# A change to a kernel

A Trainium2 kernel in raw Bass. Each change is traced through the code before it is run; then its result is given, and at the end why.

## The inputs

From the reference program:

~~~python
D_MODEL = 1024
BATCH = 1
SEQ = 512
DEPTH = 1
N_HEADS = 16
HEAD_DIM = 64
N_KV = 4
HPG = N_HEADS // N_KV
ATTN_DIM = N_HEADS * HEAD_DIM
KV_DIM = N_KV * HEAD_DIM
CMP_BLOCK = 32
CMP_STRIDE = 16
CMP_HIDDEN = 256
SEL_BLOCK = 64
N_SEL = 16
WINDOW = 512
Q_BLOCK = 128
FORCE_BONUS = 1e4
LRU_WIDTH = 1024
LRU_BLOCKS = 16
LRU_BW = LRU_WIDTH // LRU_BLOCKS
CONV_W = 4
LRU_C = 8.0
D_FF = -(-8 * D_MODEL // 768) * 256
IN_DIM = ATTN_DIM + 6 * KV_DIM + 3 * N_HEADS + 2 * LRU_WIDTH + 2 * D_MODEL
EPS = 1e-6
DEPTH_2 = 2
CHUNK = 64
QBLK = 128
POOL_WIDTH = D_MODEL
POOL_GROUPS = 4
POOL_GROUP = POOL_WIDTH // POOL_GROUPS
POOL_WINDOWS = (2, 4, 8, 16)
DIFF_QK_DIM = 128
DIFF_V_DIM = 2 * DIFF_QK_DIM
DIFF_HEADS = D_MODEL // DIFF_V_DIM
DIFF_QK_WIDTH = DIFF_HEADS * 2 * DIFF_QK_DIM
DIFF_V_WIDTH = DIFF_HEADS * DIFF_V_DIM
ROT_DIM = DIFF_QK_DIM // 4
ROPE_THETA = 500000.0
N_BRANCHES = 2
IN_WIDTH = POOL_WIDTH + 2 * DIFF_QK_WIDTH + DIFF_V_WIDTH + N_BRANCHES * D_MODEL
def setup_inputs(seed=0):
    out = dict(first_inputs(seed))
    for name, value in second_inputs(seed + 1).items():
        if name != "x":
            out[name + "_2"] = value
    return out
def setup_inputs(seed=0):
    import zlib
    import numpy as np
    out = dict(_drawn_inputs(seed))
    spreads = {}
    factors = {'norm1_g': 4.325,
     'q_norm_g': 8.0,
     'k_norm_g': 8.0,
     'cmp_pos_k': 8.0,
     'cmp_b1_k': 8.0,
     'cmp_b2_k': 21.795,
     'cmp_b1_v': 23.353,
     'cmp_b2_v': 8.0,
     'lru_ba': 8.0,
     'lru_bi': 8.0,
     'norm2_g': 3.099,
     'norm1_g_2': 2.991,
     'q_norm_g_2': 7.037,
     'k_norm_g_2': 6.734,
     'lam_k1_2': 3.096,
     'subln_g_2': 35.154,
     'pool_scale_2': 5.596,
     'norm2_g_2': 3.45}
    for name, (base, spread) in spreads.items():
        noise = np.random.default_rng([zlib.crc32(name.encode()), seed]).standard_normal(out[name].shape)
        drawn = base * np.exp(spread * noise) if base else spread * noise
        out[name] = __import__('jax').numpy.asarray(drawn.astype(out[name].dtype))
    for name, factor in factors.items():
        out[name] = (out[name] * factor).astype(out[name].dtype)
    return out
~~~

## The kernel

This version passes the check below. Parts that the changes do not touch are left out, as marked.

~~~python
from contextlib import ExitStack
import numpy as np
import concourse.bass as bass
from concourse import mybir
F32 = mybir.dt.float32
F32R = mybir.dt.float32r
ALU = mybir.AluOpType
ACT = mybir.ActivationFunctionType
AX = mybir.AxisListType
P = 128
T = 512
TT = T // P
D = 1024
KT = D // P
# ... lines 15 to 82 left out
    at = CONST["edge"].start
# ... lines 84 to 91 left out
class Steps:
    def __init__(self, sem, names):
        self.sem, self.names = sem, {x: i for i, x in enumerate(names)}
    def at(self, n, name=None):
        return n * len(self.names) + (len(self.names) if name is None else self.names[name] + 1)
# ... lines 97 to 108 left out
def build(nc, a, out):
    with ExitStack() as ctx:
# ... lines 111 to 159 left out
        qz = pl(2, 2, T, dt=F32R)
# ... lines 161 to 235 left out
        psA = pb("psA", 2, T)
        psS = pb("psS", 2, T)
# ... lines 238 to 277 left out
        qi_act = steps("query_hi", ["head0", "head1"])
        q_pe = steps("query_sums", ["sum"])
# ... lines 280 to 282 left out
        us_pe = steps("unit_scores", ["s0", "s1", "s2", "s3"])
        um_dve = steps("unit_maxima", ["max0", "max1", "max2", "max3", "neg"])
        ue_act = steps("unit_exps", ["e0", "e1", "e2", "e3"])
        ug_dve = steps("unit_gates", ["rec", "gate"])
        up_dve1 = steps("unit_probabilities", ["k0", "k1", "k2", "k3"])
        ut_pe = steps("unit_transposed", ["all"])
# ... lines 289 to 292 left out
        cm_dve = steps("compressed_maxima", ["add", "max", "sub"])
# ... lines 294 to 306 left out
        lr_dve = steps("lru_vector", ["tap0", "tap1", "tap2", "tap3", "lo", "w0", "w1", "one", "rec", "ratio",
                                      "ix", "b", "scan", "out", "out_lo"])
# ... lines 309 to 353 left out
        def _(sp):
            def load(c, s, parts, dst=None, settle=False):
# ... lines 356 to 360 left out
                for lo, hi, src in parts:
                    sp.dma_start(slot[:, lo:hi, :] if dst is None else dst(slot, lo), src).then_inc(wload[s], 16)
# ... lines 363 to 457 left out
        def _(pool):
# ... lines 459 to 474 left out
            def bias_of(n, hd, c=False):
                h = CONST["slope"].start + n + 8 * hd
                dst, name = (cbias, "cdist") if c else (bias, "dist")
                dist = con[:, CONST[name]]
                nc.gpsimd.tensor_tensor(dst[:, hd, :], dist, con[:, h:h + 1].broadcast_to(list(dist.shape)), ALU.mult).then_inc(b_pool.sem, 1)
            def query_lo(n):
                pool.wait_ge(b_pool.sem, b_pool.at(n, "head1" if n == 0 else "compressed1"))
                for hd in range(2):
                    rows = slice(hd * HD, (hd + 1) * HD)
                    pool.wait_ge(qi_act.sem, qi_act.at(n, f"head{hd}"))
                    nc.gpsimd.tensor_tensor(qz[rows, hd, 1, :], h_t[rows, :], hi_f(qz[rows, hd, 0, :]), ALU.subtract).then_inc(ql_pool.sem, 1)
                    pool.wait_ge(ql_pool.sem, ql_pool.at(n, f"lo{hd}"))
# ... lines 487 to 496 left out
            for n in range(8):
                if n < 6:
                    split_query(n + 2)
                if n < 7:
                    pool.wait_ge(um_dve.sem, um_dve.at(4 * n + 1, "max3"))
                    bias_of(n + 1, 0)
                    pool.wait_ge(cm_dve.sem, cm_dve.at(n, "add"))
                    bias_of(n + 1, 0, True)
                    bias_of(n + 1, 1, True)
                    query_lo(n + 1)
                    pool.wait_ge(um_dve.sem, um_dve.at(4 * n + 3, "max3"))
                    bias_of(n + 1, 1)
            with pool.Fori(C_LRU // RAW, C_ALL // RAW) as i:
                for s in range(RAW):
                    split(i * RAW + s, i, s)
        def tail_pe(pe, chunk, free, proj, norm, c0, t0, src, k, n, ff):
            with pe.Fori(0, 4) as i:
                for s in range(2):
                    proj(c0 + i * 2 + s, t0 + i * 2 + s, s, lambda h, kt: src[:, h, kt, :])
            norm(k, n + 7)
            with pe.Fori(0, FT) as i:
                for s in range(2):
                    proj(c0 + 8 + i * 2 + s, t0 + 8 + i * 2 + s, s)
            pe.wait_ge(ff_dve.sem, ff_dve.at(ff + FT - 1))
            settled(pe)
            c1, t1 = c0 + 8 + 2 * FT, t0 + 8 + 2 * FT
            with pe.Fori(0, 4) as i:
                for m in range(2):
                    free(t1 + i * 2 + m)
                    for q in range(3):
                        s = 3 * m + q
                        chunk(c1 + i * 6 + s, s, psA[:, m, :], lambda h, kt: hid[:, h, q * KT + kt, :],
                              min(KT, FT - q * KT), q == 0, q == 2)
            norm(k + 1, n + 15)
        def attention_pe(pe, free, three, compressed, compressed_norm):
            mm = nc.tensor.matmul
            def query(n, kts):
                if kts[0] == 0:
                    if n < 2:
                        pe.wait_ge(drained.sem, drained.at(T_CMP + n))
                    else:
                        free(T_Q + n)
                    if n:
                        pe.wait_ge(q_dve.sem, q_dve.at(n - 1, "newton"))
                    pe.wait_ge(wsplit.sem, wsplit.at(C_Q + n))
                for kt in kts:
                    i = three(psA[:, n % 2, :], lambda h: wsp[:, n % 2, h, kt, :], lambda h: xg[:, h, kt, :], kt == 0, kt == KT - 1, True)
                if kts[-1] == KT - 1:
# ... lines 545 to 550 stand in the diff
                if U % 4 == 0 and 0 in xs:
                    pe.wait_ge(ql_pool.sem, ql_pool.at(n))
                for x in xs:
# ... lines 554 to 561 stand in the diff
                    three(psS[:, x % 2, 0:w], lambda h: qz[:, hd, h, qt * P:(qt + 1) * P],
                          lambda h: kn[:, br, n // 4, h, 0:w], True, True).then_inc(us_pe.sem, 1)
            def transposes(U):
                if U:
                    pe.wait_ge(ul_dve.sem, ul_dve.at(U - 1))
                for qt in range(TT):
                    pe.wait_ge(up_dve1.sem, up_dve1.at(U, f"k{qt}"))
                    for kt in range(qt + 1):
                        to = PT_AT[kt] + (qt - kt) * P
                        i = nc.tensor.transpose(psT[:, to // T, to % T:to % T + P],
                                                Pm[:, U % 2, P_AT[qt] + kt * P:P_AT[qt] + (kt + 1) * P], ident)
                i.then_inc(ut_pe.sem, 1)
            def values(U):
                n, hd, br = U // 4, U % 4 // 2, U % 2
                if br == 0 and U:
                    pe.wait_ge(ol_dve.sem, ol_dve.at(U // 2 - 1))
                pe.wait_ge(ul_dve.sem, ul_dve.at(U))
                for kt in range(TT):
                    w = T - kt * P
                    i = three(psO[:, kt * P:T], lambda h: vtok[:, br, h, kt, n // 4 * P:(n // 4 + 1) * P],
                              lambda h: PT[:, h, PT_AT[kt]:PT_AT[kt] + w], br == 0 and kt == 0, False, True)
# ... lines 583 to 591 stand in the diff
                pe.wait_ge(cp_dve.sem, cp_dve.at(n))
                if n < 7:
                    pe.wait_ge(q_dve.sem, q_dve.at(n + 1, "newton"))
                for qt in range(TT):
                    i = nc.tensor.transpose(psA[0:HD, n % 2, qt * P:(qt + 1) * P],
                                            Pc[:, qt, :, :].rearrange("p h n -> p (h n)"), ident)
                i.then_inc(ct_pe.sem, 1)
            def c_values(n, hd):
                pe.wait_ge(cl_dve.sem, cl_dve.at(n))
                three(psO[:, :], lambda h: vc[:, h, n // 4, :], lambda h: PTc[h][:, :], False, True, True).then_inc(cv_pe.sem, 1)
            x4 = range(4)
            query(0, range(KT))
            pe.wait_ge(drained.sem, drained.at(T_CMP + 1))
            query_sums(0)
            compressed()
            query(1, range(KT))
            pe.wait_ge(kv_dve.sem, kv_dve.at(0, "v"))
            scores(0, (0, 1))
            compressed_norm()
            scores(0, (2, 3))
# ... lines 612 to 644 stand in the diff
            def chunk(c, s, dst, rhs, kts=KT, first=True, last=True):
                pe.wait_ge(wsplit.sem, wsplit.at(c))
                w = wsp[:, s % SPLIT]
                for kt in range(kts):
                    for n, (wh, xh) in enumerate(((0, 0), (0, 1), (1, 0))):
                        i = mm(dst, w[:, wh, kt, :], rhs(xh, kt), start=first and kt == 0 and n == 0,
                               stop=last and kt == kts - 1 and n == 2)
                i.then_inc(used.sem, 1)
            def free(t):
                pe.wait_ge(drained.sem, drained.at(t - 2))
            def rhs_x(h, kt):
                return xg[:, h, kt, :]
            def proj(c, t, s, rhs=rhs_x):
                free(t)
                chunk(c, s, psA[:, s % 2, :], rhs)
            def three(dst, lh, rh, start=False, stop=False, skip=False):
                for n, (x, y) in enumerate(((0, 0), (0, 1), (1, 0))):
                    i = mm(dst, lh(x), rh(y), start=start and n == 0, stop=stop and n == 2, skip_group_check=skip)
                return i
            def norm(k, n):
                pe.wait_ge(res_dve.sem, res_dve.at(n))
                mm(psO[:, :], ones, acc[:, :], start=True, stop=True).then_inc(nm_pe.sem, 1)
            def headnorm(n, sums, w=T):
                pe.wait_ge(hn_act.sem, hn_act.at(n, "square"))
                mm(psO[:, 0:w], sums, h_sq[:, 0:w], start=True, stop=True).then_inc(hn_pe.sem, 1)
            def headnorm2(n, x):
                if x:
                    pe.wait_ge(h2_dve.sem, h2_dve.at(n * 4 + (x - 1), "newton"))
                pe.wait_ge(h2_act.sem, h2_act.at(n * 4 + x, "square"))
                mm(psO[:, :], ones, sq[:, x % 2, :], start=True, stop=True).then_inc(h2_pe.sem, 1)
            def values2(n, x):
                pe.wait_ge(v2_raw.sem, v2_raw.at(n * 2 + x))
                for t in range(TT):
                    i = nc.tensor.transpose(psT[:, x, t * P:(t + 1) * P], raw2[:, 4 + x, t * P:(t + 1) * P], ident)
                i.then_inc(v2_pe.sem, 1)
            def scores2(n):
                pe.wait_ge(h2_lo.sem, h2_lo.at(n * 4 + 3))
                for c in range(2):
                    for x, qt in enumerate((3, 2, 1, 0)):
                        if c or x >= 2:
                            pe.wait_ge(a2_dve.sem, a2_dve.at(n, f"max{c}_{x - 2}" if x >= 2 else f"max0_{x + 2}"))
                        three(psS[:, x % 2, 0:P * (qt + 1)], lambda h: qk2[:, c, h, qt * P:(qt + 1) * P],
# ... lines 687 to 696 left out
            def products2(n):
                pe.wait_ge(a2_dve.sem, a2_dve.at(n, "lo"))
                for d in range(2):
                    for kt in range(TT):
                        w = T - kt * P
                        i = three(psS[:, d, kt * P:T], lambda h: vtok2[:, h, kt, d * P:(d + 1) * P],
# ... lines 703 to 711 left out
            for f in range(KT):
# ... lines 713 to 716 left out
                for t in range(TT):
                    i = nc.tensor.transpose(psA[:, f % 2, t * P:(t + 1) * P], xin[:, t, f * P:(f + 1) * P], ident)
# ... lines 719 to 725 left out
            nc.tensor.transpose(psS[:, 1, 0:PAR_N], prow[0:PAR_N, :], con[0:PAR_N, 0:PAR_N]).then_inc(su_pe.sem, 1)
            nc.tensor.transpose(psS[:, 1, 256:256 + 2 * PAR2_N], prow2[0:2 * PAR2_N, :],
                                con[0:2 * PAR2_N, 0:2 * PAR2_N]).then_inc(su_pe.sem, 1)
            pe.wait_ge(cg_dve.sem, cg_dve.at(0, "gw_lo"))
            for kt in range(KT):
                i = three(psS[0:48, 0, :], lambda h: gw[:, h, kt, :], lambda h: xg[:, h, kt, :], kt == 0, kt == KT - 1)
# ... lines 732 to 749 left out
            for kv, bank in enumerate((psA, psS)):
                for s in range(4):
# ... lines 752 to 754 left out
                    chunk(C_CMP + 4 * kv + s, s, bank[:, m, 0:160].rearrange("p (g n) -> p g n", n=32),
                          lambda h, kt: E[:, kv, h, :, half * KT + kt:half * KT + kt + 249:8],
                          first=half == 0, last=half == 1)
# ... lines 758 to 765 left out
            def compressed():
                pe.wait_ge(drained.sem, drained.at(T_CMP + 3))
                for kt in range(2):
                    i = three(psS[:, 0, 0:P], lambda h: w2[:, 0, h, kt, :], lambda h: hidr[:, 0, h, kt, :], kt == 0, kt == 1)
                for g in range(GROUPS):
                    for kt in range(2):
                        i = three(psS[0:32, 1, 256 + g * HD:256 + (g + 1) * HD],
# ... lines 773 to 778 left out
            attention_pe(pe, free, three, compressed, compressed_norm)
            pe.wait_ge(lw_dve.sem, lw_dve.at(0))
            with pe.Fori(0, KT) as m:
# ... lines 782 to 785 left out
                for w in range(2):
                    three(psS[:, w, :], lambda h: bd[:, h, w, :], lambda h: xcr[:, h, :], True, True).then_inc(lr_pe.sem, 1)
# ... lines 788 to 796 left out
            with pe.Fori(0, LAYERS) as l:
# ... lines 798 to 840 left out
                for g in range(4):
                    c, t = c0 + (L_PW + g), t0 + (U_PW + 2 * g)
                    pe.wait_ge(wsplit.sem, wsplit.at(c))
                    for m in range(2):
                        free(t + m)
                        for k in range(2):
                            i = three(psA[:, m, :], lambda x: wsp[:, g % SPLIT, x, 2 * k + m, :],
# ... lines 848 to 862 left out
        def _(dve):
# ... lines 864 to 869 left out
            def drain(c, t, s, dst):
                dve.wait_ge(used.sem, used.at(c))
                v.scalar_tensor_tensor(dst, psA[:, s % 2, :], -0.5, c_rs[:, :], ALU.mult, ALU.mult).then_inc(drained.sem, 1)
            def flat(b):
                return b[:, :, :, :].rearrange("p h k t -> p h (k t)")
            def residual(n, m, s, gain, add, c=None):
                x = xT[:, :, :].rearrange("p k t -> p (k t)")[:, bass.ds(m * T, T)]
                g2 = flat(xg)
                if add:
                    dve.wait_ge(used.sem, used.at(c))
                    v.tensor_tensor(x, x, psA[:, s, :], ALU.add).then_inc(drained.sem, 1)
# ... lines 881 to 883 left out
                if not add and n:
                    dve.wait_ge(res_dve.sem, res_dve.at(n - 1))
                dve.wait_ge(res_act.sem, res_act.at(n, "square"))
                v.tensor_tensor(acc[:, :], acc[:, :], sq[:, s, :], ALU.add).then_inc(res_dve.sem, 1)
            def norm(k):
                dve.wait_ge(nm_act.sem, nm_act.at(k))
                v.scalar_tensor_tensor(n_b[:, :], psO[:, :], D * EPS, n_r2[:, :], ALU.add, ALU.mult).then_inc(nm_dve.sem, 1)
# ... lines 891 to 895 left out
            def headnorm(n, src, gain, dst_lo, dst_hi, dim, w=T):
                dve.wait_ge(hn_act.sem, hn_act.at(n, "root2"))
                v.scalar_tensor_tensor(n_b[:, 0:w], psO[:, 0:w], dim * EPS, n_r2[:, 0:w], ALU.add, ALU.mult).then_inc(hn_dve.sem, 1)
# ... lines 899 to 906 left out
            def setup_copy(f):
                dve.wait_ge(su_pe.sem, 2 + f)
                v.tensor_copy(xT[:, f, :], psA[:, f % 2, :]).then_inc(drained.sem, 1)
# ... lines 910 to 945 left out
            link(v.tensor_copy(par[:, KT:], psS[:, 1, KT:PAR_N]))
            link(v.tensor_copy(par2[:, 0:2 * PAR2_N], psS[:, 1, 256:256 + 2 * PAR2_N]))
# ... lines 948 to 953 left out
            v.scalar_tensor_tensor(gsc[0:48, :], psS[0:48, 0, :], -0.5, c_rs[0:48, :], ALU.mult, ALU.mult).then_inc(cg_dve.sem, 1)
# ... lines 955 to 969 left out
            for n in range(4):
                kv, m = n // 2, n % 2
                dve.wait_ge(used.sem, used.at(C_CMP + 2 * n + 1))
                bank = (psA, psS)[kv]
                v.tensor_tensor(bcol[:, n:n + 1], bank[:, m, P:P + 1], pcol("b1v" if kv else "b1k", m), ALU.add).then_inc(ch_dve.sem, 1)
                dve.wait_ge(ch_act.sem, ch_act.at(n))
                v.tensor_tensor(hidr[:, kv, 1, m], hidc[:, m, :], hi_f(hidr[:, kv, 0, m]), ALU.subtract).then_inc(drained.sem, 1)
            def query(n):
                drain(C_Q + n, T_Q + n, n, qraw[:, :])
            def query_norm(n):
                dve.wait_ge(qr_act.sem, qr_act.at(n))
                v.scalar_tensor_tensor(n_b[:, :], psA[:, (n + 1) % 2, :], HD * EPS, n_r2[:, :], ALU.add, ALU.mult).then_inc(q_dve.sem, 1)
                dve.wait_ge(q_dve.sem, q_dve.at(n, "newton"))
                v.scalar_tensor_tensor(n_b[:, :], n_b[:, :], 3.0, n_r0[:, :], ALU.subtract, ALU.mult).then_inc(q_dve.sem, 1)
                dve.wait_ge(q_dve.sem, q_dve.at(n, "scale"))
                if n:
                    dve.wait_ge(ql_pool.sem, ql_pool.at(n - 1))
                v.scalar_tensor_tensor(h_t[:, :], qraw[:, :], pcol("qg"), n_b[:, :], ALU.mult, ALU.mult).then_inc(q_dve.sem, 1)
            def maxima(U, xs):
                n, hd, o = U // 4, U % 4 // 2, 32 * (U % 2)
                dve.wait_ge(b_pool.sem, b_pool.at(n, f"head{hd}"))
                for x in xs:
                    qt = TT - 1 - x
                    w = P * (qt + 1)
                    dve.wait_ge(us_pe.sem, us_pe.at(U, f"s{x}"))
                    v.tensor_tensor_reduce(out=Pm[:, U % 2, P_AT[qt]:P_AT[qt] + w], in0=bias[:, hd, T - w:T],
                                           in1=psS[:, x % 2, 0:w], scale=1.0, scalar=-3e38, op0=ALU.add,
                                           op1=ALU.max, accum_out=st[:, o + qt:o + qt + 1]).then_inc(um_dve.sem, 1)
                if 3 in xs:
                    dve.wait_ge(um_dve.sem, um_dve.at(U, "max3"))
                    v.tensor_scalar(st[:, o + 4:o + 8], st[:, o:o + 4], -HD ** -0.5, None, ALU.mult).then_inc(um_dve.sem, 1)
            def probabilities(U):
                n, hd, br, o = U // 4, U % 4 // 2, U % 2, 32 * (U % 2)
                dve.wait_ge(ue_act.sem, ue_act.at(U))
                v.reciprocal(st[:, o + 12:o + 16], st[:, o + 8:o + 12]).then_inc(ug_dve.sem, 1)
                dve.wait_ge(ug_dve.sem, ug_dve.at(U, "rec"))
                g = 3 * (n + 8 * hd) + 1 + br
                v.tensor_tensor(st[:, o + 16:o + 20].unsqueeze(2), st[:, o + 12:o + 16].unsqueeze(2), gates[:, :, g:g + 1],
                                ALU.mult).then_inc(ug_dve.sem, 1)
                dve.wait_ge(ug_dve.sem, ug_dve.at(U))
                for qt in range(TT):
                    pq = Pm[:, U % 2, P_AT[qt]:P_AT[qt] + P * (qt + 1)]
                    v.tensor_scalar(pq, pq, st[:, o + 16 + qt:o + 17 + qt], None, ALU.mult).then_inc(up_dve1.sem, 1)
            def lo(U):
                dve.wait_ge(uh_act.sem, uh_act.at(U))
                v.tensor_tensor(PT[:, 1, :], psT[:, :, :].rearrange("p b t -> p (b t)")[:, 0:1280], hi_f(PT[:, 0, :]),
                                ALU.subtract).then_inc(ul_dve.sem, 1)
            pcq = Pc[:, :, :, :].rearrange("p q h n -> p h q n")
            def per_row(o):
                return cst[:, o:o + 8].rearrange("p (h q o) -> p h q o", h=2, o=1).broadcast_to([P, 2, TT, 32])
# ... lines 1020 to 1026 stand in the diff
                dve.wait_ge(cm_dve.sem, cm_dve.at(n, "max"))
                v.tensor_tensor(pcq, pcq, per_row(0), ALU.subtract).then_inc(cm_dve.sem, 1)
            def c_probabilities(n):
                def step(i, name):
                    i.then_inc(cp_dve.sem, 1)
                    dve.wait_ge(cp_dve.sem, cp_dve.at(n, name))
                dve.wait_ge(ce_act.sem, ce_act.at(n))
                mask = con[:, CONST["cmask"]].rearrange("p (q n) -> p q n", n=32).unsqueeze(1).broadcast_to([P, 2, TT, 32])
                step(v.tensor_tensor(pcq, pcq, mask, ALU.mult), "mask")
                step(v.tensor_reduce(cst[:, 8:16].rearrange("p (h q) -> p h q", h=2), pcq, AX.X, ALU.add), "sum")
                step(v.tensor_scalar(cst[:, 16:24], cst[:, 8:16], 1e-30, None, ALU.max), "guard")
                step(v.reciprocal(cst[:, 24:32], cst[:, 16:24]), "rec")
                gt = gates[:, :, :].rearrange("p q (h m r) -> p h q m r", h=2, r=3)[:, :, :, n, 0:1]
                step(v.tensor_tensor(cst[:, 32:40].rearrange("p (h q o) -> p h q o", h=2, o=1),
                                     cst[:, 24:32].rearrange("p (h q o) -> p h q o", h=2, o=1), gt, ALU.mult), "gate")
                v.tensor_tensor(pcq, pcq, per_row(32), ALU.mult).then_inc(cp_dve.sem, 1)
            def c_lo(n):
                dve.wait_ge(ch_act2.sem, ch_act2.at(n))
                v.tensor_tensor(PTc[1][0:HD, :], psA[0:HD, n % 2, :], hi_f(PTc[0][0:HD, :]), ALU.subtract).then_inc(cl_dve.sem, 1)
            def out_lo(n, hd):
# ... lines 1047 to 1060 stand in the diff
                v.memset(qz[HD - hd * HD:P - hd * HD, hd, :, :].bitcast(F32), 0.0).then_inc(pad_dve.sem, 1)
                v.memset(PTc[hd][HD:P, :].bitcast(F32), 0.0).then_inc(pad_dve.sem, 1)
            query(0)
            query_norm(0)
            dve.wait_ge(kv_pe.sem, 1)
            v.tensor_scalar(kcraw[:, :], psS[:, 0, 0:P], pcol("b2k"), None, ALU.add).then_inc(kv_dve.sem, 1)
            v.tensor_tensor(vcraw[0:32], psS[0:32, 1, 256:512].rearrange("p (g d) -> p g d", d=HD),
                            b2v[0:32, :].unsqueeze(1).broadcast_to([32, GROUPS, HD]), ALU.add).then_inc(kv_dve.sem, 1)
            dve.wait_ge(kv_dve.sem, kv_dve.at(0, "v"))
            dve.wait_ge(pad_dve.sem, pad_dve.at(0, "vc"))
            def diagonal(h, b):
                return vc[32 * b:32 * b + 32, h, :, b * HD:(b + 1) * HD]
            for b in range(2):
                v.tensor_copy(diagonal(0, b), vcraw[0:32, b::2, :]).then_inc(kv_dve.sem, 1)
            for b in range(2):
                dve.wait_ge(kv_dve.sem, kv_dve.at(0, f"v_hi{b}"))
                if b:
                    v.tensor_copy(vcraw2[32:64], vcraw[0:32]).then_inc(kv_dve.sem, 1)
                    dve.wait_ge(kv_dve.sem, kv_dve.at(0, "v_moved"))
                src = (vcraw, vcraw2)[b][32 * b:32 * b + 32, b::2, :]
                v.tensor_tensor(diagonal(1, b), src, hi_f(diagonal(0, b)), ALU.subtract).then_inc(kv_dve.sem, 1)
            query(1)
            dve.wait_ge(ql_pool.sem, ql_pool.at(0))
# ... lines 1084 to 1103 stand in the diff
            dve.wait_ge(cv_pe.sem, cv_pe.at(15))
            link(v.memset(acc[:, :], 0.0))
            lam = par[:, PAR["lam"]]
            z, f1, f2, f3 = (small[:, 16 + 8 * j:24 + 8 * j] for j in range(4))
            v.scalar_tensor_tensor(z, lam, -1.0, lam, ALU.mult, ALU.max).then_inc(sp_dve.sem, 1)
            dve.wait_ge(sp_act.sem, 1)
            link(v.tensor_scalar(f1, z, 2.0, None, ALU.add))
            link(v.reciprocal(f2, f1))
            link(v.tensor_tensor(f1, z, f2, ALU.mult))
            link(v.tensor_tensor(f2, f1, f1, ALU.mult))
            link(v.tensor_scalar(f3, f2, 1.0 / 19, None, ALU.mult))
            for odd in (17, 15, 13, 11, 9, 7, 5, 3):
                link(v.scalar_tensor_tensor(f3, f3, 1.0 / odd, f2, ALU.add, ALU.mult))
            link(v.scalar_tensor_tensor(f3, f3, 1.0, f1, ALU.add, ALU.mult))
            link(v.tensor_scalar(f1, lam, -8.0, 0.0, ALU.mult, ALU.max))
            link(v.scalar_tensor_tensor(small[:, 0:8], f3, 16.0, f1, ALU.mult, ALU.add))
            link(v.tensor_scalar(small[:, 8:16], small[:, 0:8], -1.0, None, ALU.mult))
            v.memset(bd[:, :, :, :].bitcast(F32), 0.0).then_inc(lw_dve.sem, 1)
            v.memset(lx[:, 0:3], 0.0).then_inc(lw_dve.sem, 1)
            dve.wait_ge(lw_dve.sem, lw_dve.at(0))
            dve.wait_ge(lw_in, 32)
            def col(name, i):
                return par[:, bass.ds(i + PAR[name].start, 1)]
            r_, i_, t_, a_, u_ = lt
            s_, o_ = t_, i_
            with dve.Fori(0, KT) as m:
                def step(i):
                    i.then_inc(lr_dve.sem, 1)
                def own(name):
                    dve.wait_ge(lr_dve.sem, lr_dve.at(m, name))
                def act(name):
                    dve.wait_ge(lr_act.sem, lr_act.at(m, name))
                c, t = C_LRU + m * 4, T_LRU + m * 4
                drain(c, t, 0, lx[:, 3:T + 3])
                dve.wait_ge(drained.sem, drained.at(t))
                step(v.tensor_scalar(xc[:, :], lx[:, 3:T + 3], col("cw", m + 3 * KT), col("cb", m), ALU.mult, ALU.add))
                for k in range(3):
                    own(f"tap{k}")
                    step(v.scalar_tensor_tensor(xc[:, :], lx[:, 2 - k:T + 2 - k], col("cw", m + (2 - k) * KT), xc[:, :],
                                                ALU.mult, ALU.add))
                drain(c + 1, t + 1, 1, gl[:, :])
# ... lines 1145 to 1153 left out
                step(v.tensor_scalar(u_[:, :], t_[:, :], 1.0, None, ALU.add))
# ... lines 1155 to 1160 left out
                v.tensor_tensor(mixT[:, :, :].rearrange("p k t -> p (k t)")[:, bass.ds(m * T, T)], mg[:, :], psA[:, 1, :],
# ... lines 1162 to 1166 left out
                step(v.tensor_tensor_scan(o_[:, :], a_[:, :], u_[:, :], 0.0, ALU.mult, ALU.add))
# ... lines 1168 to 1172 left out
                own("out_lo")
            mrgf, mixf = flat(attnT), mixT[:, :, :].rearrange("p k t -> p (k t)")
            with dve.Fori(0, KT) as m:
# ... lines 1176 to 1180 left out
                v.tensor_tensor(gl[:, :], mg[:, :], psA[:, 1, :], ALU.mult).then_inc(drained.sem, 1)
                dve.wait_ge(drained.sem, drained.at(t + 1))
                v.tensor_tensor(xc[:, :], gl[:, :], mixf[:, at], ALU.add).then_inc(mx_dve.sem, 1)
# ... lines 1184 to 1212 left out
            def rotated2(n, x):
# ... lines 1214 to 1222 left out
                v.tensor_tensor(raw2[r32, x, :], raw2[r32, x, :], rot[r32, :], ALU.add).then_inc(h2_rot.sem, 1)
            def headnorm2(n, x):
                c = n * 4 + x
                dve.wait_ge(h2_root.sem, h2_root.at(c, "root2"))
                v.scalar_tensor_tensor(n_b[:, :], psO[:, :], QK2 * EPS, n_r2[:, :], ALU.add, ALU.mult).then_inc(h2_dve.sem, 1)
# ... lines 1228 to 1240 left out
            def softmax2(n):
# ... lines 1242 to 1245 left out
                for c in range(2):
                    o = 32 * c
                    for x, qt in enumerate((3, 2, 1, 0)):
# ... lines 1249 to 1251 left out
                        step(v.tensor_tensor_reduce(out=Pm2[:, c, P_AT[qt]:P_AT[qt] + w], in0=con2[:, CON2["chunk"]][:, T - w:T],
                                                    in1=psS[:, x % 2, 0:w], scale=1.0, scalar=-3.3e38, op0=ALU.add, op1=ALU.max,
# ... lines 1254 to 1265 left out
                for qt in range(TT):
                    at = slice(P_AT[qt], P_AT[qt] + P * (qt + 1))
                    own(f"scale{qt}")
                    step(v.scalar_tensor_tensor(Pm2[:, 0, at], Pm2[:, 1, at], st2[:, 48 + qt:49 + qt], Pm2[:, 0, at], ALU.mult, ALU.add))
# ... lines 1270 to 1273 left out
            def out2(n, h):
                dve.wait_ge(a2_act.sem, a2_act.at(n, "root2"))
                v.scalar_tensor_tensor(n_b[:, :], psT[:, 2, :], V2 * EPS, n_r2[:, :], ALU.add, ALU.mult).then_inc(a2_dve.sem, 1)
# ... lines 1277 to 1284 left out
            with dve.Fori(0, LAYERS) as l:
# ... lines 1286 to 1351 left out
                def pool2(m):
# ... lines 1353 to 1358 left out
                    for k in range(g + 1):
                        dst, b = (ya, yb)[k % 2], 1 << k
                        lo = 2 * b - 1
                        upool(v.tensor_tensor(dst[:, lo:T + 16], src[:, lo:T + 16], src[:, lo - b:T + 16 - b], ALU.add))
# ... lines 1363 to 1381 left out
                for m in range(KT):
                    dve.wait_ge(used.sem, used.at(c0 + (L_PW + m // 2)))
                    v.tensor_scalar(poolT[:, m, :], psA[:, m % 2, :], layer_col("ps", m), None, ALU.mult).then_inc(drained.sem, 1)
# ... lines 1385 to 1387 left out
                with dve.Fori(0, KT) as m:
# ... lines 1389 to 1396 left out
                    v.tensor_tensor(mt2[:, :], mg2[:, 0, :], mg2[:, 1, :], ALU.add).then_inc(m2_dve.sem, 1)
# ... lines 1398 to 1404 left out
        def _(act):
# ... lines 1406 to 1467 left out
            for n in range(4):
                kv, m = n // 2, n % 2
                act.wait_ge(ch_dve.sem, n + 1)
                bank = (psA, psS)[kv]
                ac(hidc[:, m, :], bank[:, m, 0:P], ACT.Gelu_apprx_tanh, bias=bcol[:, n:n + 1]).then_inc(ch_act.sem, 1)
                act.wait_ge(ch_act.sem, ch_act.at(n, "gelu"))
                ac(hidr[:, kv, 0, m], hidc[:, m, :], ACT.Copy).then_inc(ch_act.sem, 1)
            logexp()
            def query_square(n):
                act.wait_ge(drained.sem, drained.at(T_Q + n))
                ac(h_sq[:, :], qraw[:, :], ACT.Square).then_inc(qs_act.sem, 1)
            def query_roots(n):
                act.wait_ge(q_pe.sem, q_pe.at(n))
                roots(psA[:, (n + 1) % 2, :], HD, qr_act, n)
            def query_hi(n):
                act.wait_ge(q_dve.sem, q_dve.at(n, "apply"))
                for hd in range(2):
                    rows = slice(hd * HD, (hd + 1) * HD)
                    ac(qz[rows, hd, 0, :], h_t[rows, :], ACT.Copy).then_inc(qi_act.sem, 1)
            def exps(U):
                o = 32 * (U % 2)
                act.wait_ge(um_dve.sem, um_dve.at(U))
                for qt in range(TT):
                    pq = Pm[:, U % 2, P_AT[qt]:P_AT[qt] + P * (qt + 1)]
                    ac(pq, pq, ACT.Exp, bias=st[:, o + 4 + qt:o + 5 + qt], scale=HD ** -0.5,
                       accum_out=st[:, o + 8 + qt:o + 9 + qt]).then_inc(ue_act.sem, 1)
            def hi(U):
                act.wait_ge(ut_pe.sem, ut_pe.at(U))
                if U:
                    act.wait_ge(uv_pe.sem, uv_pe.at(U - 1))
                ac(PT[:, 0, :], psT[:, :, :].rearrange("p b t -> p (b t)")[:, 0:1280], ACT.Copy).then_inc(uh_act.sem, 1)
            def c_exps(n):
                act.wait_ge(cm_dve.sem, cm_dve.at(n))
                pcf = Pc[:, :, :, :].rearrange("p q h n -> p (q h n)")
                ac(pcf, pcf, ACT.Exp, scale=HD ** -0.5).then_inc(ce_act.sem, 1)
            def c_hi(n):
                act.wait_ge(ct_pe.sem, ct_pe.at(n))
                ac(PTc[0][0:HD, :], psA[0:HD, n % 2, :], ACT.Copy).then_inc(ch_act2.sem, 1)
            def out_hi(n, hd):
                rows = slice(hd * HD, (hd + 1) * HD)
                act.wait_ge(cv_pe.sem, cv_pe.at(2 * n + hd))
                ac(attnT[rows, 0, n, :], psO[rows, :], ACT.Copy).then_inc(oh_act.sem, 1)
            query_square(0)
            query_roots(0)
            query_hi(0)
            act.wait_ge(kv_dve.sem, kv_dve.at(0, "k"))
            headnorm(4, kcraw[:, :], kc[:, 0], HD, P)
# ... lines 1515 to 1538 stand in the diff
                if n < 6:
                    query_square(n + 2)
            out_hi(7, 1)
            act.wait_ge(ol_dve.sem, ol_dve.at(15))
            for w, name in enumerate(("lru_wa", "lru_wi")):
                act.dma_start(lruw[:, w, :, :], a[name][0].rearrange("(m b) k j -> (b k) m j", b=2)).then_inc(lw_in, 16)
            z = small[:, 16:24]
            act.wait_ge(sp_dve.sem, 1)
            ac(z, z, ACT.Exp, scale=-1.0).then_inc(sp_act.sem, 1)
            act.wait_ge(lw_in, 32)
            act.wait_ge(lw_dve.sem, lw_dve.at(0))
            def col(name, i):
                return par[:, bass.ds(i + PAR[name].start, 1)]
            r_, i_, t_, a_, u_ = lt
            s_, o_ = t_, i_
            with act.Fori(0, KT) as m:
                def step(i):
                    i.then_inc(lr_act.sem, 1)
                def own(name):
                    act.wait_ge(lr_act.sem, lr_act.at(m, name))
                def dve(name):
                    act.wait_ge(lr_dve.sem, lr_dve.at(m, name))
                dve("tap3")
                step(ac(xcr[:, 0], xc[:, :], ACT.Copy))
                for b in range(2):
                    rw = slice(b * HD, (b + 1) * HD)
                    raw = lruw[:, :, :, :].rearrange("p w m j -> p w (m j)")[rw, :, bass.ds(m * HD, HD)]
                    step(ac(bd[rw, 0, :, rw], raw, ACT.Copy))
                act.wait_ge(drained.sem, drained.at(T_LRU + m * 4 + 1))
                step(ac(gl[:, :], gl[:, :], ACT.Gelu_apprx_tanh))
                act.wait_ge(drained.sem, drained.at(T_LRU + m * 4 + 2))
                step(ac(mg[:, :], mg[:, :], ACT.Sigmoid))
                act.wait_ge(lr_pe.sem, lr_pe.at(m))
                step(ac(r_[:, :], psS[:, 0, :], ACT.Sigmoid, bias=col("ba", m)))
                step(ac(i_[:, :], psS[:, 1, :], ACT.Sigmoid, bias=col("bi", m)))
                own("r")
                step(ac(t_[:, :], r_[:, :], ACT.Tanh, scale=small[:, bass.ds(m, 1)]))
                step(ac(a_[:, :], r_[:, :], ACT.Exp, scale=small[:, bass.ds(m + 8, 1)]))
                dve("ratio")
                step(ac(s_[:, :], u_[:, :], ACT.Sqrt, scale=2.0))
                dve("out")
                step(ac(flat(lruT)[:, 0, bass.ds(m * T, T)], u_[:, :], ACT.Copy))
# ... lines 1581 to 1633 left out
            def outsquares2(n):
                act.wait_ge(a2_pe.sem, a2_pe.at(n, "v"))
                for d in range(2):
                    ac(os2[:, d, :], psS[:, d, :], ACT.Copy).then_inc(a2_act.sem, 1)
                    ac(Pm2[:, 1, d * T:(d + 1) * T], psS[:, d, :], ACT.Square).then_inc(a2_act.sem, 1)
# ... lines 1639 to 1704 left out
def kernel(**inputs):
# ... lines 1706 to 1710 left out
    args = {name: nc.dram_tensor(f"in_{name}", x.shape, F32, kind="ExternalInput").ap() for name, x in arrays.items()}
    out = nc.dram_tensor("result", (1, T, D), F32, kind="ExternalOutput").ap()
    build(nc, args, out)
    ran = run_bass_kernel_spmd(nc, [{f"in_{name}": x for name, x in arrays.items()}], core_ids=[0])
    return ran.results[0]["result"]
~~~

## The check

Each version is built for the chip and then run in the instruction-level simulator with its race detector on. The run must end, and the outputs must be finite and agree with the reference within bounds. A version can fail by a data race, a semaphore race, a deadlock, NaN or inf, wrong values, a read of memory that it has not written, or a refusal by the build. The simulator fills memory that was never written with NaN and refuses most reads of bytes that still belong to an earlier tile.

## Change 1, to the kernel above

~~~diff
--- before.py
+++ after.py
@@ -545,6 +545,8 @@
                     i.then_inc(used.sem, 1)
             def query_sums(n):
                 pe.wait_ge(qs_act.sem, qs_act.at(n))
+                if n:
+                    pe.wait_ge(cm_dve.sem, cm_dve.at(n - 1, "add"))
                 mm(psA[:, (n + 1) % 2, :], blk, h_sq[:, :], start=True, stop=True).then_inc(q_pe.sem, 1)
             def scores(U, xs):
                 n, hd, br = U // 4, U % 4 // 2, U % 2
@@ -554,8 +556,6 @@
                     qt = TT - 1 - x
                     if x >= 2:
                         pe.wait_ge(um_dve.sem, um_dve.at(U, f"max{x - 2}"))
-                    elif U % 4 == 2 or U == 1:
-                        pe.wait_ge(cm_dve.sem, cm_dve.at(n, "add")) if U > 1 else pe.wait_ge(um_dve.sem, um_dve.at(0, f"max{x + 2}"))
                     elif U:
                         pe.wait_ge(um_dve.sem, um_dve.at(U - 1, f"max{x + 2}"))
                     w = P * (qt + 1)
@@ -583,9 +583,9 @@
                 i.then_inc(uv_pe.sem, 1)
             def c_scores(n):
                 for hd in range(2):
-                    pe.wait_ge(um_dve.sem, um_dve.at(4 * n + 1, f"max{hd + 2}"))
                     for qt in range(TT):
-                        i = three(psS[:, hd, qt * 32:qt * 32 + 32], lambda h: qz[:, hd, h, qt * P:(qt + 1) * P],
+                        at = hd * P + qt * 32
+                        i = three(psA[:, n % 2, at:at + 32], lambda h: qz[:, hd, h, qt * P:(qt + 1) * P],
                                   lambda h: kc[:, h, 32 * (2 * (n // 4) + hd):32 * (2 * (n // 4) + hd) + 32], True, True)
                 i.then_inc(cs_pe.sem, 1)
             def c_transposes(n):
@@ -612,33 +612,23 @@
             scores(1, x4)
             pe.wait_ge(hn_dve.sem, hn_dve.at(4))
             c_scores(0)
+            def unit(U, *beside):
+                if U + 2 < 32:
+                    scores(U + 2, (0, 1))
+                transposes(U)
+                if U + 2 < 32:
+                    scores(U + 2, (2, 3))
+                for f, *args in beside:
+                    f(*args)
+                values(U)
             for n in range(8):
-                U, last = 4 * n, n == 7
-                transposes(U)
-                scores(U + 2, x4)
-                if not last:
-                    query_sums(n + 1)
-                values(U)
-                transposes(U + 1)
-                scores(U + 3, x4)
-                c_transposes(n)
-                values(U + 1)
+                U, last, ahead = 4 * n, n == 7, n < 6
+                unit(U, *[(query_sums, n + 1)] * (not last))
+                unit(U + 1, (c_transposes, n))
                 c_values(n, 0)
-                transposes(U + 2)
-                if not last:
-                    scores(U + 4, x4)
-                if n < 6:
-                    query(n + 2, range(4))
-                values(U + 2)
-                transposes(U + 3)
-                if not last:
-                    scores(U + 5, x4)
-                if n < 6:
-                    query(n + 2, range(4, KT))
-                values(U + 3)
+                unit(U + 2, *[(c_scores, n + 1)] * (not last), *[(query, n + 2, range(3))] * ahead)
+                unit(U + 3, *[(query, n + 2, range(3, KT))] * ahead)
                 c_values(n, 1)
-                if not last:
-                    c_scores(n + 1)
         @block.tensor
         def _(pe):
             mm = nc.tensor.matmul
@@ -1020,7 +1010,7 @@
             def c_maxima(n):
                 dve.wait_ge(b_pool.sem, b_pool.at(n, "compressed1"))
                 dve.wait_ge(cs_pe.sem, cs_pe.at(n))
-                v.tensor_tensor(pcq, psS[:, :, 0:P].rearrange("p h (q n) -> p h q n", n=32),
+                v.tensor_tensor(pcq, psA[:, n % 2, 0:2 * P].rearrange("p (h q n) -> p h q n", h=2, n=32),
                                 cbias[:, :, :].rearrange("p h (q n) -> p h q n", n=32), ALU.add).then_inc(cm_dve.sem, 1)
                 dve.wait_ge(cm_dve.sem, cm_dve.at(n, "add"))
                 v.tensor_reduce(cst[:, 0:8].rearrange("p (h q) -> p h q", h=2), pcq, AX.X, ALU.max).then_inc(cm_dve.sem, 1)
@@ -1047,14 +1037,15 @@
                 rows = slice(hd * HD, (hd + 1) * HD)
                 dve.wait_ge(oh_act.sem, oh_act.at(2 * n + hd))
                 v.tensor_tensor(attnT[rows, 1, n, :], psO[rows, :], hi_f(attnT[rows, 0, n, :]), ALU.subtract).then_inc(ol_dve.sem, 1)
-            def unit(U, extra=None):
-                if U + 2 < 32:
-                    maxima(U + 2, (0, 1))
+            def unit(U, out=None):
                 if U + 1 < 32:
                     probabilities(U + 1)
+                if out is not None:
+                    out_lo(*out)
+                if U + 2 < 32:
+                    dve.wait_ge(ut_pe.sem, ut_pe.at(U))
+                    maxima(U + 2, (0, 1))
                 lo(U)
-                if extra is not None:
-                    c_lo(extra)
                 if U + 2 < 32:
                     maxima(U + 2, (2, 3))
             for hd in range(2):
@@ -1084,20 +1075,22 @@
             headnorm(4, kcraw[:, :], pcol("kg", 0), kc[:, 1], kc[:, 0], HD, P)
             maxima(0, range(4))
             maxima(1, range(4))
+            c_maxima(0)
             probabilities(0)
+            c_probabilities(0)
             for n in range(8):
                 U, last = 4 * n, n == 7
-                if n:
-                    out_lo(n - 1, 1)
-                c_maxima(n)
-                unit(U)
+                unit(U, (n - 1, 1) if n else None)
                 if not last:
                     query_norm(n + 1)
-                c_probabilities(n)
-                unit(U + 1, n)
-                out_lo(n, 0)
-                unit(U + 2)
+                unit(U + 1)
+                c_lo(n)
+                unit(U + 2, (n, 0))
+                if not last:
+                    c_maxima(n + 1)
                 unit(U + 3)
+                if not last:
+                    c_probabilities(n + 1)
                 if n < 6:
                     query(n + 2)
             out_lo(7, 1)
@@ -1515,24 +1508,26 @@
             query_square(1)
             exps(0)
             exps(1)
+            c_exps(0)
             for n in range(8):
                 U, last = 4 * n, n == 7
                 if n:
                     out_hi(n - 1, 1)
                 hi(U)
-                c_exps(n)
                 if not last:
                     query_roots(n + 1)
                 exps(U + 2)
                 hi(U + 1)
                 c_hi(n)
+                if not last:
+                    act.wait_ge(us_pe.sem, us_pe.at(U + 3))
+                    query_hi(n + 1)
                 exps(U + 3)
-                if not last:
-                    query_hi(n + 1)
                 out_hi(n, 0)
                 hi(U + 2)
                 if not last:
                     exps(U + 4)
+                    c_exps(n + 1)
                 hi(U + 3)
                 if not last:
                     exps(U + 5)
~~~

### Trace

1. The hunks in order.
 - PE `query_sums(n)`: gains a wait on `cm_dve.at(n-1,"add")` for n>0; writes `psA[:, (n+1)%2]`.
 - PE `scores`: the special `U % 4 == 2 or U == 1` branch goes; x<2 now always waits `um_dve.at(U-1, max{x+2})`. Bank psS.
 - PE `c_scores`: target moves from psS to `psA[:, n%2, 0:256]`; its `um_dve` wait goes.
 - PE schedule: `unit(U)` puts half of `scores(U+2)` before and half after `transposes(U)`; c_scores(n+1) moves into unit 4n+2; the query split becomes 3/5.
 - DVE `c_maxima`: reads `psA[:, n%2, 0:2P]`.
 - DVE `unit`: probabilities, out_lo, a new wait on `ut_pe.at(U)`, maxima (0,1), lo, maxima (2,3).
 - DVE main loop: c_maxima and c_probabilities are issued ahead for n+1; c_lo(n) and out_lo move.
 - ACT: c_exps is issued ahead; `query_hi(n+1)` moves before exps(U+3) behind `us_pe.at(U+3)`.

2. psS without c_scores. scores(1) x=0 waits max2 of unit 0 and x=1 waits max3, the last readers of banks 0 and 1. Units 2 and 31 follow the same rule, and x>=2 waits max{x-2} of its own unit. For U=0, the preceding `kv_dve.at(0,"v")` wait covers the compressed reads. The removed cm wait guarded c_maxima's read of psS, which no longer exists.

3. psA bank 0 in the first trip. query(0) wrote bank 0; query_sums(0) waits qs_act(0), and ACT squared only after `drained.at(T_Q + n)`, so the drain precedes c_scores(0). qz is ready by ql_pool(0), waited in scores(0), and kc by hn_dve(4). query_sums(1) then overwrites bank 0: does c_maxima(0) still read it? `cm_dve.at(n - 1, "add")` with n=1 orders that. c_transposes(0) writes bank 0 after q_dve(1,"newton"), the last read of the sums; the root read comes before it through qr_act. query(2) starts bank 0 only after c_values(0,0), whose cl_dve(0) wait follows both c_hi and c_lo.

4. psA bank 1 for n=1. c_scores(1) in unit 2 writes bank 1, which held query(1). Its drain was observed through qs_act(1) in unit 0's query_sums(1). query_sums(2) in unit 4 writes bank (2+1)%2=1 behind cm_dve(1,"add"). The middle trip n=4 has c_scores(5) on bank 1 and query(6) on bank 0, the same pattern. At n=6, c_scores(7) uses bank 1 with query(7) drained via qs_act(7); at n=7, c_transposes(7) on bank 1 waits cp_dve(7), which follows c_maxima(7).

5. Could query's open accumulation lose its has_written bits? query(n+2) opens bank n%2 in unit 4n+2, after c_scores(n+1) in the other bank, and closes in unit 4n+3. Between them PE writes only psO, psS and psT. The Trainium skill's PSUM page limits a first-matmul clear to its own 2 KiB bank, so the partial sum survives. The eight c_scores groups in one bank are each finished before the next starts and use disjoint columns at hd*128+qt*32; data already written is untouched by a bit clear.

6. Layout: `at = hd * P + qt * 32` matches `(h q n)` with h=2, q=4, n=32. One PSUM operand goes to a DVE add, which is legal. Bank conflicts: c_maxima(n+1) reads bank (n+1)%2 while PE may write query(n+2) into n%2, a different bank.

7. Pm slot reuse: scores(U+2) now starts before transposes(U), so might maxima(U+2) overwrite Pm[U%2] while PE reads it? `dve.wait_ge(ut_pe.sem, ut_pe.at(U))` stands before maxima (0,1); ut_pe is on the last transpose, and the tensor-engine page states that matmuls complete in program order. The st columns are safe too: probabilities(U) waited ue_act(U), so exps(U) has finished reading the negated maxima.

8. qz overwritten early: query_hi(n+1) now runs before exps(U+3). Readers are scores 4n..4n+3 and c_scores(n). us_pe(U+3) is reached only at the fourth score of unit 4n+3, and c_scores(n) sits in an earlier PE slot. Pool's low half follows through qi_act. c_scores(n+1) comes after scores(4n+4), which waits ql_pool(n+1), so it sees the new query.

9. Pc and cbias. c_maxima(n+1) writes Pc while c_transposes(n) may read it; DVE has passed c_lo(n), which waits ch_act2(n), which ACT raises after ct_pe(n). cbias for n+1 is written by Pool after cm_dve(n,"add"), and c_maxima(n+1) waits compressed1. PTc: c_hi(n+1) follows ct_pe(n+1), issued after c_values(n,1) on PE.

10. Deadlock, trip 0. PE: scores(0), scores(1), c_scores(0). DVE: maxima 0 and 1, c_maxima(0), probabilities(0), then c_probabilities(0) needing c_exps(0); ACT issues it after exps(0), exps(1). PE unit 0: scores(2) first half waits unit 1's max2/max3, transposes(0) waits up_dve1(0). DVE passes ut_pe(0), then max0/max1 of 2 release scores (2,3), then query_sums(1). ACT hi(0), query_roots(1); DVE lo(0), maxima (2,3), query_norm(1). Nothing waits backwards.

11. Trip n, second half. ACT: hi(U+1), c_hi(n), us_pe(U+3), query_hi(n+1), exps(U+3), out_hi(n,0). PE reaches c_transposes(n) after scores(U+3,(2,3)), which need DVE maxima (0,1) of U+3, placed before lo. DVE c_lo(n) releases c_values(n,0), hence out_hi. DVE unit(U+2) does out_lo(n,0) before its ut wait, and PE values(U+2) waits that ol_dve later. Pool's query_lo(n+1) needs qi_act(n+1) and um of 4n+1, both earlier, so scores(4n+4) opens.

12. Trip n, end. PE c_scores(n+1) precedes values(U+2); DVE c_maxima(n+1) then feeds ACT c_exps(n+1), issued after exps(U+4), whose maxima come from DVE unit(U+2). hi(U+3) follows and frees lo(U+3). c_probabilities(n+1) finds ce_act set, then query(n+2) drains and query_square follows. At n=7 the guards remove U+2>=32, query and c_scores work; out_lo(7,1) meets out_hi(7,1). The weight-split waits are in left-out lines; query(n) ends two trips before query(n+2).

13. Semaphore counts: um, up, ut, cm and cp are still raised in index order, each by one engine, so no threshold can be met by the wrong increment.

14. Weighing: no fault found. The riskiest access is c_scores in psA's rotating banks, closed by `cm_dve.at(n - 1, "add")` and the qs_act/drained chain; next is Pm reuse, closed by the ut_pe wait. The forecast is a pass.

Verdict before the run: it passes the check (chance of passing: 88 in 100).

### Result

The version passed the check.

## Why change 1 passed

A near version failed with a data race:

~~~text
RaceCondition: Single-core race (core 0)
WRITE(b26_74) without proper synchronization with prior op READ(b26_74) which is PE instruction #705, but this WRITE is only synchronized with PE instructions through #695.
Prior Instruction I-2782 :  PE Matmult wait:S[unit_probabilities]>=4 out=[dt.float32@psT_set+384:[[1536, 128], [1, 128]]] in=[dt.float32@b5_53_set:[[1204, 128], [1, 128]], dt.float32@b26_74_set+768:[[2560, 128], [1, 128]]] start_tensor_calc=True stop_tensor_calc=True is_transpose=True tile_size=(128, 128) tile_position=(0, 0) 
[cut]
~~~

From that version to this one:

~~~diff
--- before.py
+++ after.py
@@ -1039,10 +1039,11 @@
                 v.tensor_tensor(attnT[rows, 1, n, :], psO[rows, :], hi_f(attnT[rows, 0, n, :]), ALU.subtract).then_inc(ol_dve.sem, 1)
             def unit(U, out=None):
-                if U + 2 < 32:
-                    maxima(U + 2, (0, 1))
                 if U + 1 < 32:
                     probabilities(U + 1)
                 if out is not None:
                     out_lo(*out)
+                if U + 2 < 32:
+                    dve.wait_ge(ut_pe.sem, ut_pe.at(U))
+                    maxima(U + 2, (0, 1))
                 lo(U)
                 if U + 2 < 32:
~~~

The place that could most easily have broken is the reuse of a `Pm` slot. `maxima(U + 2, …)` writes `Pm[:, U % 2]`, the slot that `transposes(U)` on PE still reads.

In the kernel before the change, `transposes(U)` stood before `scores(U + 2, x4)`. The `us_pe` wait inside `maxima` therefore also covered the transposes, since the Trainium skill's TensorE page says matmuls start and complete in program order. The new PE `unit` issues `scores(U + 2, (0, 1))` before `transposes(U)`, so `us_pe.at(U + 2, "s0")` no longer implies them. The rule is that a wait covers only PE work up to the increment it names.

The line that restores the order is `dve.wait_ge(ut_pe.sem, ut_pe.at(U))` before `maxima(U + 2, (0, 1))`. The semaphore is raised by the last transpose of unit U.

The near version lacks that wait. Its message names a PE transpose waiting `unit_probabilities>=4`, which is unit 0's `k3`, reading `b26_74` at 768. The writer is not printed. It is likely `maxima(2, …)` with x = 0, since a writer synchronized only through #695 fits: three matmuls of x = 1 and six transposes for qt 0 to 2 make 696 to 704, and qt 3 begins at #705.

On a chip. No chip run of this version is shown, and a pass in the simulator leaves that open.

The trace in hindsight. The forecast was right. Step 7 decided it: it asked whether `maxima(U+2)` could overwrite `Pm[U%2]` while PE reads it, and closed that with the `ut_pe` wait, which is the line whose absence the near version's race exposes. Step 14 ranked that access second, though the near run shows it to be a real hazard. The pass agrees with the deadlock walk of steps 10 to 12 for the simulated schedule. The weight-split point in step 12 rested on left-out lines, and said so.

To carry over. When PE work is reordered so that the next unit's scores precede the current unit's transposes, check each buffer whose reuse was ordered only by waiting on those scores, and look for a wait on the transposes themselves.
